# A change to a kernel

A Trainium2 kernel in Tile for eight cores. Each change is traced through the code before it is run; then its result is given, and at the end why.

## The inputs

From the reference program:

~~~python
D_MODEL = 2048
BATCH = 1
SEQ = 256
DEPTH = 1
EPS = 1e-6
N_BRANCH = 3
BRANCH_WIDTH = D_MODEL // 4
SGU_GROUPS = 8
SGU_GROUP_DIM = BRANCH_WIDTH // SGU_GROUPS
SGU_CHUNK = 128
MOBA_HEADS = 8
MOBA_HEAD_DIM = BRANCH_WIDTH // MOBA_HEADS
MOBA_BLOCK = 256
MOBA_TOPK = 3
MOBA_QBLOCK = 64
POOL_WINDOWS = (2, 4, 8, 16)
POOL_GROUPS = 4
POOL_GROUP_DIM = BRANCH_WIDTH // POOL_GROUPS
IN_SPLIT_POINTS = tuple(BRANCH_WIDTH * i for i in range(1, 7))
IN_WIDTH = 6 * BRANCH_WIDTH + N_BRANCH * D_MODEL
D_FF = 11 * D_MODEL // 4
CONV_WIDTH = 3
N_MOD = 6
kernel_name = "hybrid_sgu_moba_pool_block"
_first_inputs = setup_float32
_narrow_inputs = setup_float32
~~~

The reference program's inputs, by name, type and shape, before any split over the cores:

~~~text
x: bfloat16 [1, 256, 2048]
c: bfloat16 [1, 2048]
g_pre_mix: bfloat16 [1, 2048]
g_post_mix: bfloat16 [1, 2048]
g_pre_ffn: bfloat16 [1, 2048]
g_post_ffn: bfloat16 [1, 2048]
w_ada: bfloat16 [1, 2048, 12288]
b_ada: bfloat16 [1, 12288]
w_in: bfloat16 [1, 2048, 9216]
b_in: bfloat16 [1, 9216]
sgu_norm_g: bfloat16 [1, 512]
sgu_w: bfloat16 [1, 8, 128, 128]
sgu_b: bfloat16 [1, 8, 128]
pool_w: bfloat16 [1, 4, 128, 128]
pool_scale: bfloat16 [1, 512]
w_sgu_out: bfloat16 [1, 512, 2048]
w_moba_out: bfloat16 [1, 512, 2048]
w_pool_out: bfloat16 [1, 512, 2048]
w_out: bfloat16 [1, 2048, 2048]
w_up: bfloat16 [1, 2048, 11264]
w_conv: bfloat16 [1, 3, 11264]
b_conv: bfloat16 [1, 11264]
w_down: bfloat16 [1, 5632, 2048]
~~~

## The kernel

This version passes the check below. Parts that the changes do not touch are left out, as marked.

~~~python
import ml_dtypes
import numpy as np
import concourse.bass as bass
from concourse import mybir
from concourse.kernels.custom_comms.operand import get_peer_info
from concourse.libnrt import PhysicalAddress, logical_to_physical_core_id
F32 = mybir.dt.float32
BF = mybir.dt.bfloat16
ACT = mybir.ActivationFunctionType
ALU = mybir.AluOpType
AX = mybir.AxisListType
EPS = 1e-6
ALL = ("core_a", "core_b", "hbm")
GROUPS = [list(range(8))]
def input_shard_spec():
    return {
        "w_sgu_out": (None, None, ALL),
        "w_moba_out": (None, None, ALL),
        "w_pool_out": (None, None, ALL),
        "w_out": (None, ALL, None),
        "w_down": (None, ALL, None),
        "sgu_w": (None, ALL, None, None),
        "sgu_b": (None, ALL, None),
        "sgu_norm_g": (None, ALL),
    }
def _const_tables():
    ident = np.eye(128, dtype=np.float32)
# ... lines 28 to 39 left out
    bf = ml_dtypes.bfloat16
    return ident.astype(bf), core.reshape(1024, 385).astype(bf)
def kernel(tc, ins, outs):
    nc = tc.nc
    V, S, G, T = nc.vector, nc.scalar, nc.gpsimd, nc.tensor
# ... lines 45 to 49 left out
    b_in, b_ada = ins["b_in"][0], ins["b_ada"][0]
    with (
        tc.sbuf_pool(name="sb", bufs=1) as sb,
        tc.sbuf_pool(name="wk", bufs=2) as wk,
        tc.sbuf_pool(name="wr", bufs=6) as wr,
        tc.sbuf_pool(name="wf", bufs=6) as wf,
        tc.sbuf_pool(name="wc", bufs=8) as wc,
        tc.psum_pool(name="ps", bufs=8) as pp,
    ):
        fixed, plan = [], []
        def bank(shape, dt=F32, name="bank"):
            if plan:
                return fixed_bank(plan.pop(0), shape, dt)
            return pp.tile(shape, dt, name=name, tag="bank")
        def fixed_bank(i, shape, dt=F32):
            t = fixed[i][:]
            if dt != F32:
                t = t.bitcast(dt)
            t = t[0 : shape[0], 0 : int(np.prod(shape[1:]))]
            return t if len(shape) == 2 else t.rearrange("p (a b) -> p a b", a=shape[1])
        chain, hold, win = [], [], [1200000]
        def load(out, in_, window=None):
            d = nc.sync.dma_start(out=out, in_=in_)
            size = 2 * int(np.prod(out.shape))
            window = window or win[0]
            i, total = len(chain), size
            while i and total + chain[i - 1][1] <= window:
                i -= 1
                total += chain[i][1]
            if i:
                tc.add_manual_dep(
# ... lines 81 to 84 left out
            if hold:
                tc.add_manual_dep(
# ... lines 87 to 89 left out
                )
            chain.append((d, size))
            return d
        bigA = sb.tile([128, 4096], BF, name="bigA")
        bigB = sb.tile([128, 4096], BF, name="bigB")
        xg = bigA[:].rearrange("p (r f) -> p r f", r=8)
        rs = [bigA[:, 2048 * h : 2048 * h + 2048].rearrange("p (r f) -> p r f", r=8) for h in range(2)]
        y_r = [
            [bigB[:, 512 * (4 * h + b) : 512 * (4 * h + b) + 512].rearrange("p (i f) -> p i f", i=4) for b in range(3)]
# ... lines 99 to 102 left out
        modg1 = sb.tile([128, 8, 4], F32, name="modg1")
        modg2a = sb.tile([128, 8, 2], F32, name="modg2a")
        modg2b = sb.tile([128, 8, 4], F32, name="modg2b")
        modg3 = sb.tile([128, 8, 2], F32, name="modg3")
        st_r = [sb.tile([128, 8, 6], F32, name=f"st_r{h}") for h in range(2)]
        pr_r = [sb.tile([128, 8, 64], BF, name=f"pr_r{h}") for h in range(2)]
        outs_sh = [bigA, bigB, modg1, modg2a, modg2b, modg3, *st_r, *pr_r]
        wa1 = [wr.tile([128, 8, 256], BF, name=f"wa1_{i}", tag="ring") for i in range(4)]
        wb = [sb.tile([128, 8, 384], BF, name=f"wb{i}", tag=f"wb{i}") for i in range(2)]
        wgt = [[sb.tile([128, 8, 256], BF, name=f"wgt{b}{kk}", tag=f"big{2 * b + kk}") for kk in range(2)] for b in range(3)]
        wbr = [sb.tile([128, 4, 256], BF, name=f"wbr{b}") for b in range(2)]
        wpo = sb.tile([128, 4, 256], BF, name="wpo")
        wou = sb.tile([128, 2, 2048], BF, name="wou", tag="wou")
        hT = sb.tile([128, 16, 256], BF, name="hT", tag="hT")
        xboth = sb.tile([128, 2, 256], BF, name="xboth")
        xres = [xboth[:, h, :] for h in range(2)]
        idt = sb.tile([128, 128], BF, name="idt")
        msk = sb.tile([128, 384], BF, name="msk")
        cort = sb.tile([128, 385], BF, name="cort")
        rows1 = sb.tile([128, 128], BF, name="rows1")
        rows2 = sb.tile([8, 704], BF, name="rows2")
        rows3 = sb.tile([9, 256], BF, name="rows3")
        sgw = sb.tile([128, 128], BF, name="sgw")
        plw = sb.tile([128, 4, 128], BF, name="plw")
        brow = sb.tile([1, 384], BF, name="brow")
        gbc = sb.tile([128, 64], BF, name="gbc")
        gp8 = sb.tile([8, 2, 256], BF, name="gp8")
        ident = idt[:]
        keep = msk[:, 0:128]
        dist = msk[:, 128:384]
        with tc.collective(replica_groups=GROUPS, shared_outs=[t[:] for t in outs_sh], sems=27) as cc, tc.manual_schedule():
            sem_i = [0]
            def send(pieces, dst, **pat):
                sem = cc.sems[sem_i[0]]
                sem_i[0] += 1
                total = 0
                for o, i in pieces:
                    total += cc.remote_dma_broadcast_einops(o, i, remote_sem=sem, **pat)
                cc.wait_inc(sem, total, acquire=[dst])
            def rows_of(ap):
                return ap.rearrange("(r p) -> r p", p=128)
            V.memset(rows1[:], 0.0)
            mhalf = sb.tile([128, 1], F32, name="mhalf")
            V.memset(mhalf[:], -0.5)
            eps = sb.tile([128, 1], F32, name="eps")
            V.memset(eps[:], EPS)
            ones = sb.tile([1, 128], BF, name="ones")
            V.memset(ones[:], 1.0)
            pid_sp = nc.sync.partition_id()
            first = sb.tile([1, 128], F32, name="first")
# ... lines 153 to 160 left out
            def load_k(t, w, kk, col, n):
                for j in range(2):
                    r0 = 1024 * kk + 512 * j
                    load(
                        t[:, 4 * j : 4 * j + 4, :],
                        w[r0 : r0 + 512, bass.ds(pid_sp * n + col, n)].rearrange("(k p) n -> p k n", p=128),
                    )
# ... lines 168 to 170 left out
            def load_up(i, js=(0, 1)):
                tags = {"A2": "wb0", "B2": "wb1", "A3": "hT", "B3": "wou"}
                for half, nm in ((0, "A"), (1, "B")):
                    key = f"{nm}{i}"
                    if key not in wu:
                        wu[key] = sb.tile([128, 4, 768 - 64 * half], BF, name="wu" + key, tag=tags.get(key, "wu" + key))
                for j in js:
                    for half, nm in ((0, "A"), (1, "B")):
                        r0 = 512 * i + 256 * j
                        load(
                            wu[f"{nm}{i}"][:, 2 * j : 2 * j + 2, 0:704],
                            w_up[r0 : r0 + 256, bass.ds(pid_sp * 704 + 5632 * half, 704)].rearrange(
                                "(k p) n -> p k n", p=128
                            ),
                        )
            def load_down(part):
                if part == 0:
                    load(wd[5][64:128, :], w_down[640:704, :])
                for n in range(2):
                    for i in range(5):
                        if (part == 0) != (n == 0 and i < 2):
                            continue
                        s = slice(1024 * n, 1024 * n + 1024)
                        load(wd[i][:, s], w_down[128 * i : 128 * i + 128, s])
                for kk in range(2 * part):
                    t = wr.tile([128, 8, 256], BF, name=f"wa3_{kk}", tag="ring")
                    load_k(t, w_ada, kk, 2048 * 5, 256)
                    wa3.append(t)
            def load_mixer(after):
                hold.append(after)
                for kk in range(2):
                    load_k(wb[kk], w_in, kk, 0, 384)
                load_gate(0)
                load(wpo[:], ins["w_pool_out"][0].rearrange("(g p) n -> p g n", p=128))
            def load_gate(b, kks=(0, 1)):
                for kk in kks:
                    load_k(wgt[b][kk], w_in, kk, 3072 + 2048 * b, 256)
            def load_out(after):
                hold.append(after)
                load_gate(2, (1,))
                win[0] = 850000
# ... lines 212 to 220 left out
            def load_ada2(after, ms):
                hold.append(after)
                for m in ms:
                    for kk in range(2):
                        t = wr.tile([128, 8, 256], BF, name=f"wa2_{m}{kk}", tag="ring")
                        load_k(t, w_ada, kk, 2048 * m, 256)
                        wa2.append(t)
                    if m == 2:
                        vector_loads()
# ... lines 230 to 236 left out
            pid_v = nc.vector.partition_id()
            grp = sb.tile([128, 16], F32, name="grp")
            V.tensor_reduce(grp[:, 0:16], ident.rearrange("p (t q) -> p t q", q=8), AX.X, ALU.add)
            blk = sb.tile([128, 16, 8], F32, name="blk")
            V.tensor_scalar(
                blk[:], grp[:, 0:16].rearrange("p (t o) -> p t o", o=1).broadcast_to([128, 16, 8]), 1.0 / 2048.0, None, ALU.mult
            )
            perm = sb.tile([128, 128], BF, name="perm")
            V.tensor_copy(perm[:].rearrange("p (t q) -> p t q", q=8), ident.rearrange("p (q t) -> p t q", q=8))
            sel = sb.tile([8, 16, 8], BF, name="sel")
            V.tensor_copy(sel[:], idt[0:8, 0:8].rearrange("p (o q) -> p o q", o=1).broadcast_to([8, 16, 8]))
            def rstd_of(var_ap, name):
                ve = wk.tile([128, 1], F32, name="ve", tag="ve_" + name)
                V.tensor_scalar(ve[:], var_ap, EPS, None, ALU.add)
                r = wk.tile([128, 1], F32, name=name, tag=name)
                G.tensor_tensor(r[:], ve[:], mhalf[:], ALU.pow)
                return r
            blk_ = blk[:].rearrange("p t q -> p (t q)")
            ss = sb.tile([128, 2], F32, name="ss")
            for h in range(2):
                junk = wk.tile([128, 256], BF, name="jk", tag="jk")
                S.activation(junk[:], xres[h], ACT.Square, accum_out=ss[:, h : h + 1])
            pm = bank([128, 2])
            T.matmul(pm[:], blk_, ss[:], start=True, stop=True)
            ve = sb.tile([128, 2], F32, name="ve2")
            V.tensor_scalar(ve[:], pm[:], EPS, None, ALU.add)
            rx = sb.tile([128, 2], F32, name="rx")
            G.tensor_tensor(rx[:], ve[:], mhalf[:, 0:1].broadcast_to([128, 2]), ALU.pow)
            px = bank([128, 2, 2, 128], BF)
            for h in range(2):
                xn = wk.tile([128, 256], BF, name="xn", tag="xn")
                V.tensor_scalar(xn[:], xres[h], rx[:, h : h + 1], None, ALU.mult)
                for e in range(2):
                    T.transpose(px[:, h, e, :], xn[:, 128 * e : 128 * e + 128], ident)
            xs = sb.tile([128, 512], BF, name="xs")
            for h, copy in enumerate((V.tensor_copy, S.copy)):
# ... lines 273 to 276 left out
            behind = sb.tile([1, 1], BF, name="behind")
            G.tensor_copy(behind[:], wa1[2][0:1, 7, 0:1])
            send([(xg, xs[:])], xg, repeat="R p f -> S p R f")
            tp = bank([128, 128], BF)
            T.transpose(tp[:], rows1[:], ident)
            vec = sb.tile([128, 56], F32, name="vec")
            V.tensor_copy(vec[:], tp[:, 0:56])
            gpre, psc, sgb, gpre2 = vec[:, 16:32], vec[:, 32:36], vec[:, 36:37], vec[:, 40:56]
            th = sb.tile([128, 16], F32, name="th")
            S.activation(th[:], vec[:, 0:16], ACT.Tanh, scale=0.5)
            cnd = sb.tile([128, 16], F32, name="cnd")
            V.scalar_tensor_tensor(cnd[:], th[:], 1.0, vec[:, 0:16], ALU.add, ALU.mult)
            cond = sb.tile([128, 16], BF, name="cond")
            V.tensor_scalar(cond[:], cnd[:], 0.5, None, ALU.mult)
            t3 = bank([128, 2, 10], BF)
            for e in range(2):
                T.transpose(t3[:, e, 0:9], rows3[:, 128 * e : 128 * e + 128], idt[0:9, 0:9])
            vec3 = sb.tile([128, 9, 2], F32, name="vec3")
            V.tensor_copy(vec3[:].rearrange("p m e -> p e m"), t3[:, :, 0:9])
            bgh = sb.tile([128, 6], F32, name="bgh")
            V.tensor_scalar(bgh[:], vec3[:, 6:9, :].rearrange("p m e -> p (m e)"), 0.5, None, ALU.mult)
            pb = [sb.tile([128, 22, 64], BF, name=f"pb{h}") for h in range(2)]
            G.dma_start(out=brow[:], in_=b_in[bass.ds(pid_g * 384, 384)].rearrange("(o n) -> o n", o=1))
# ... lines 300 to 303 left out
            def warm_up(n):
                warm = bank([128, 256])
                for _ in range(n):
                    T.matmul(warm[:], ident, xs[:, 0:256], start=True, stop=True)
            def gemv(parts, dst, between=(), by_part=False):
                pm = bank([128, 2 * len(parts)])
                steps = [(kk, i) for kk in range(2) for i in range(len(parts))]
                if by_part:
                    steps.sort(key=lambda s: s[1])
                for n, (kk, i) in enumerate(steps):
                    for e in range(2):
                        for k in range(8):
                            T.matmul(
                                pm[:, 2 * i + e : 2 * i + e + 1],
                                parts[i][0][kk][:, k, 128 * e : 128 * e + 128],
                                cond[:, 8 * kk + k : 8 * kk + k + 1],
                                start=(n, e, k) == (0, 0, 0),
                                stop=(n, e, k) == (len(steps) - 1, 1, 7),
                            )
                    if n < len(between):
                        between[n]()
                for i, (tiles, m) in enumerate(parts):
                    d = V.tensor_tensor(dst[:, 2 * i : 2 * i + 2], pm[:, 2 * i : 2 * i + 2], vec3[:, m, :], ALU.add)
                return d
            ml1 = sb.tile([128, 4], F32, name="ml1")
            load_mixer(gemv([((wa1[0], wa1[2]), 0), ((wa1[1], wa1[3]), 1)], ml1))
            send([(modg1[:], ml1[:])], modg1[:], repeat="R p f -> S p R f")
            G.iota(
                dist, [[1, 256]], base=-128, channel_multiplier=-1, allow_small_or_imprecise_dtypes=True
            )
            G.affine_select(
# ... lines 335 to 340 left out
            def mask_loads():
                for n in range(2):
                    nc.sync.dma_start(
                        out=(sgw, plw)[n][:],
                        in_=(ins["sgu_w"][0, 0], ins["pool_w"][0].rearrange("g (p r) d -> (g p) r d", r=4))[n],
                    )
            def vector_loads():
                for n in range(2):
                    nc.sync.dma_start(out=gp8[:, n, :], in_=ins[("g_post_mix", "g_post_ffn")[n]][0].rearrange("(q f) -> q f", q=8))
                nc.sync.dma_start(
                    out=rows2[0:6, :],
                    in_=ins["w_conv"][0].rearrange("v (a n) -> (v a) n", a=2)[:, bass.ds(pid_sp * 704, 704)],
                )
                nc.sync.dma_start(
                    out=rows2[6:8, :], in_=ins["b_conv"][0].rearrange("(a n) -> a n", a=2)[:, bass.ds(pid_sp * 704, 704)]
                )
            warm_up(20)
            a1 = sb.tile([128, 8, 2], F32, name="a1")
# ... lines 359 to 369 left out
            sec = [sb.tile([128, 6, 64], BF, name=f"sec{h}") for h in range(2)]
            qT = sb.tile([64, 256], BF, name="qT")
            kT = sb.tile([64, 256], BF, name="kT")
            gu_g = [sb.tile([128, 64], F32, name=f"gug{h}") for h in range(2)]
            gu_b = [sb.tile([128, 64], F32, name=f"gub{h}") for h in range(2)]
            gvv = [sb.tile([128, 2, 64], F32, name=f"gvv{h}") for h in range(2)]
            rot = (pid_v * 6) % 8
            rot_s = (nc.scalar.partition_id() * 6) % 8
            def project():
                pts = [bank([128, 384]) for _ in range(2)]
                for g in range(4):
                    for h in range(2):
                        for k in range(4 * g, 4 * g + 4):
                            T.matmul(
                                pts[h][:], hT[:, k, 128 * h : 128 * h + 128], wb[k // 8][:, k % 8, :],
                                start=k == 0, stop=False,
                            )
                        if g == 3:
                            T.matmul(pts[h][:], ones[:], brow[:], start=False, stop=True)
                return pts
            def deal(h, pt):
                p6 = pt[:].rearrange("p (s n) -> p s n", n=64)
                d = V.tensor_copy(pb[h][:, bass.ds(rot + 8, 6), :], p6)
                S.copy(pb[h][:, bass.ds(rot_s, 6), :], p6)
                send(
                    [(pr_r[h][:], pb[h][:, 8:16, :].rearrange("p s f -> p (s f)"))], pr_r[h][:],
                    rearrange="R p (S f) -> S p R f",
                )
                return d
            def sections(h):
                for s in (1, 0, 2, 3, 5, 4):
# ... lines 401 to 405 left out
                    if h == 1 and s == 0:
                        u = sec[h][:, 0:2, :]
                        ge = wf.tile([128, 2, 2, 64], F32, name="ge", tag="f1k")
# ... lines 409 to 417 left out
            def sgu_stats(h):
                st = sb.tile([128, 6], F32, name=f"st{h}")
                d = V.bn_stats(st[:], gvv[h][:, 1, :])
                send([(st_r[h][:], st[:])], st_r[h][:], repeat="R p f -> S p R f")
                return d
            def sgu_gates(h):
                V.tensor_tensor(gu_g[h][:], gvv[h][:, 0, :], gbc[:], ALU.mult)
                V.tensor_scalar(gu_b[h][:], gvv[h][:, 0, :], sgb, None, ALU.mult)
            def share_y(h, b, src):
                send([(y_r[h][b], src)], y_r[h][b], repeat="R (p i) f -> S (R p) i f", sizes={"i": 4, "p": 16})
            def qk(h):
                tok = slice(128 * h, 128 * h + 128)
                pq = bank([128, 128], BF)
                T.transpose(pq[:], sec[h][:, 2:4, :].rearrange("p s n -> p (s n)"), ident)
                V.tensor_scalar(qT[:, tok], pq[0:64, :], 0.125, None, ALU.mult)
                V.tensor_copy(kT[:, tok], pq[64:128, :])
            def pool_branch(h):
                po = bank([64, 128])
                if h == 0:
                    T.matmul(po[:], sec[0][:, 5, :], cort[:, 0:128], start=True, stop=True)
                else:
                    T.matmul(po[:], sec[0][:, 5, :], cort[:, 128:256], start=True, stop=False)
                    T.matmul(po[:], sec[1][:, 5, :], cort[:, 256:384], start=False, stop=True)
                yp = sb.tile([64, 128], BF, name=f"yp{h}")
                V.tensor_copy(yp[:], po[:])
                share_y(h, 2, yp[:])
            def moba_scores(h):
                n = 128 * (h + 1)
                sc = bank([128, 256])
                T.matmul(sc[:, 0:n], qT[:, 128 * h : 128 * h + 128], kT[:, 0:n], start=True, stop=True)
                lg = wf.tile([128, 256], F32, name="lg", tag="f1k")
                V.scalar_tensor_tensor(lg[:, 0:n], dist[:, 256 - n : 256], slope[:, 0:1], sc[:, 0:n], ALU.mult, ALU.add)
                mx = wk.tile([128, 1], F32, name="mx", tag="mx")
                V.tensor_reduce(mx[:], lg[:, 0:n], AX.X, ALU.max, negate=True)
                ex = wf.tile([128, 256], F32, name="ex", tag="f1k")
                sm = wk.tile([128, 1], F32, name="sm", tag="sm")
                S.activation(ex[:, 0:n], lg[:, 0:n], ACT.Exp, bias=mx[:, 0:1], accum_out=sm[:])
                return ex, sm
            def moba_probs(h, ex, sm):
                return probs_turn(h, probs_norm(h, ex, sm))
            def probs_norm(h, ex, sm):
                n = 128 * (h + 1)
                ri = wk.tile([128, 1], F32, name="ri", tag="ri")
                V.reciprocal(ri[:], sm[:])
                pr = wk.tile([128, 256], BF, name="pr", tag="pr")
                V.tensor_scalar(pr[:, 0:n], ex[:, 0:n], ri[:, 0:1], None, ALU.mult)
                return pr
            def probs_turn(h, pr):
                ptp = bank([128, 2, 128], BF)
                for a in range(h + 1):
                    T.transpose(ptp[:, a, :], pr[:, 128 * a : 128 * a + 128], ident)
                pT = wk.tile([128, 2, 128], BF, name="pT", tag="pT")
                V.tensor_copy(pT[:, 0 : h + 1, :], ptp[:, 0 : h + 1, :])
                return pT
            def moba_values(h, pT):
                ov = bank([64, 128])
                for a in range(h + 1):
                    T.matmul(ov[:], sec[a][:, 4, :], pT[:, a, :], start=a == 0, stop=a == h)
                ym = sb.tile([64, 128], BF, name=f"ym{h}")
                V.tensor_copy(ym[:], ov[:])
                share_y(h, 1, ym[:])
            def sgu_rstd(h):
                mv = wk.tile([128, 2], F32, name="mv", tag="mv")
                V.bn_aggr(mv[:], st_r[h][:].rearrange("p r f -> p (r f)"))
                return mv, rstd_of(mv[:, 1:2], "rv")
            def sgu_norm(h, mv, r):
                vn = wk.tile([128, 64], BF, name="vn", tag="vn")
                V.tensor_scalar(vn[:], gvv[h][:, 1, :], mv[:, 0:1], r[:, 0:1], ALU.subtract, ALU.mult)
                return vn
            def sgu_mix(h, vn):
                mx = bank([128, 64])
                T.matmul(mx[:], sgT[:], vn[:], start=True, stop=True)
                y1 = wk.tile([128, 64], F32, name="y1", tag="y1")
                V.tensor_tensor(y1[:], mx[:], gu_g[h][:], ALU.mult)
                y2 = wk.tile([128, 64], BF, name="y2", tag="y2")
                V.tensor_tensor(y2[:], y1[:], gu_b[h][:], ALU.add)
                return y2
            def sgu_send(h, y2):
                yt = bank([64, 128], BF)
                T.transpose(yt[:], y2[:], ident)
                ys = sb.tile([64, 128], BF, name=f"ys{h}")
                d = V.tensor_copy(ys[:], yt[:])
                share_y(h, 0, ys[:])
                return d
            gt = [sb.tile([128, 2, 256], BF, name=f"gt{b}") for b in range(3)]
            def gate(b, c, h0=0, nh=2):
                for _ in gate_steps(b, c, h0, nh):
                    pass
            def gate_steps(b, c, h0, nh):
                tok = slice(128 * h0, 128 * (h0 + nh))
                pg = bank([128, 128 * nh])
                for k in range(16):
                    T.matmul(
                        pg[:], wgt[b][k // 8][:, k % 8, 128 * c : 128 * c + 128], hT[:, k, tok], start=k == 0, stop=k == 15
                    )
                    if k == 7:
                        yield
                S.activation(gt[b][:, c, tok], pg[:], ACT.Tanh, bias=bgh[:, 2 * b + c : 2 * b + c + 1], scale=0.5)
                yield
            plT = sb.tile([128, 4, 128], BF, name="plT")
            wpp = sb.tile([128, 4, 256], BF, name="wpp")
            sgT = sb.tile([128, 128], BF, name="sgT")
            slope = sb.tile([128, 1], F32, name="slope")
            def sgu_weights():
                tq = bank([128, 128], BF)
                T.transpose(tq[:], sgw[:], ident)
                V.tensor_tensor(sgT[:], tq[:], keep, ALU.mult)
            def pool_transposes():
                tl = bank([128, 4, 128], BF)
                for i in range(4):
                    T.transpose(tl[:, i, :], plw[:, i, :], ident)
                for g in range(4):
                    s = slice(32 * g, 32 * g + 32)
                    V.tensor_scalar(plT[:, :, s], tl[:, :, s], psc[:, g : g + 1], None, ALU.mult)
            def pool_weights():
                for i2 in range(2):
                    pw = bank([128, 2, 256])
                    for i in range(2):
                        for g in range(4):
                            T.matmul(
                                pw[32 * g : 32 * g + 32, i, :],
                                plT[:, 2 * i2 + i, 32 * g : 32 * g + 32],
                                wpo[:, g, :],
                                start=True,
                                stop=True,
                                tile_position=(0, 32 * g),
                            )
                    S.copy(wpp[:, 2 * i2 : 2 * i2 + 2, :], pw[:])
            mg = [sb.tile([128, 2, 128], BF, name=f"mg{h}") for h in range(2)]
            def merge(h):
                tok = slice(128 * h, 128 * h + 128)
                parts = []
                for b, w in enumerate((wbr[0], wbr[1], wpp)):
                    pb_ = bank([128, 2, 128])
                    for c in range(2):
                        for i in range(4):
# ... lines 554 to 556 left out
                    parts.append((pb_, wf.tile([128, 2, 128], F32, name=f"mg{b}", tag="f1k")))
                yield
                for b, (pb_, t) in enumerate(parts):
                    if b == 2:
                        V.tensor_tensor(parts[0][1][:], parts[0][1][:], parts[1][1][:], ALU.add)
                        yield
                    V.scalar_tensor_tensor(t[:], gt[b][:, :, tok], 1.0, pb_[:], ALU.add, ALU.mult)
                yield
                V.tensor_tensor(mg[h][:], parts[0][1][:], parts[2][1][:], ALU.add)
                yield
            evac = []
            def partial_out(h, lhs, rhs, nk, scale, between=()):
                sbp = wk.tile([128, 2048], BF, name="sbp", tag="sbp")
                sem = cc.sems[sem_i[0]]
                sem_i[0] += 1
                total = 0
                for n, (c0, c1) in enumerate(((0, 512), (512, 1024), (1024, 1536), (1536, 1792), (1792, 2048))):
                    po = bank([128, c1 - c0])
                    for k in range(nk):
                        T.matmul(po[:], lhs(k), rhs(k, c0, c1), start=k == 0, stop=k == nk - 1)
                    o = sbp[:, c0:c1]
                    if n in (1, 4):
                        d = V.tensor_scalar(o, po[:], scale, None, ALU.mult)
                    else:
                        evac.append(S.activation(o, po[:], ACT.Copy, scale=scale))
                    if n < len(between):
                        between[n]()
                    total += cc.remote_dma_broadcast_einops(
                        rs[h][c0 // 16 : c1 // 16], o, remote_sem=sem,
                        rearrange="R (S t) (q f) -> S (q t) R f", sizes={"t": 16, "q": (c1 - c0) // 256},
                    )
                cc.wait_inc(sem, total, acquire=[rs[h]])
                return d
            def w_out_half(h, between=()):
                return partial_out(h, lambda k: mg[h][:, k, :], lambda k, c0, c1: wou[:, k, c0:c1], 2, 0.5, between)
            def spread(src, name):
                mb = wk.tile([128, 2, 16, 8], BF, name="mb", tag="mb")
                pb_ = bank([128, 2, 128])
                for e in range(2):
                    V.tensor_copy(mb[:, e], src[:, :, e].rearrange("p (o r) -> p o r", o=1).broadcast_to([128, 16, 8]))
                    T.matmul(pb_[:, e, :], mb[:, e].rearrange("p t r -> p (t r)"), ident, start=True, stop=True)
                return pb_[:].rearrange("p e d -> p (e d)")
            gpb = [sb.tile([128, 256], F32, name=f"gpb{i}") for i in range(2)]
            gg1, gg2 = gpb
            ml2a = sb.tile([128, 2], F32, name="ml2a")
            ml2b = sb.tile([128, 4], F32, name="ml2b")
            ml3 = sb.tile([128, 2], F32, name="ml3")
            cw = sb.tile([128, 44], F32, name="cw")
            def small_tables():
                for i in range(2):
                    pb_ = bank([128, 256])
                    T.matmul(pb_[:], sel[:].rearrange("p t q -> p (t q)"), gp8[:, i, :], start=True, stop=True)
                    S.copy(gpb[i][:], pb_[:])
            def tap_tables():
                tw = bank([128, 6, 8], BF)
                for i in range(5):
                    T.transpose(tw[:, i, :], rows2[:, 128 * i : 128 * i + 128], idt[0:8, 0:8])
                T.transpose(tw[0:64, 5, :], rows2[:, 640:704], idt[0:8, 0:8])
                cw3 = cw[:].rearrange("p (v i) -> p v i", i=11)
                for a in range(2):
                    V.tensor_copy(cw3[:, :, 6 * a : 6 * a + 5], tw[:, 0:5, a::2].rearrange("p i v -> p v i"))
                    V.tensor_copy(cw3[64 * a : 64 * a + 64, :, 5], tw[0:64, 5, a::2])
            def reduced(r, between=lambda: None):
                py = bank([128, 256])
                for k in range(8):
                    if k == 2:
                        between()
                    T.matmul(py[:], perm[:], r[:, k, :], start=k == 0, stop=k == 7)
                return py
            x2 = [sb.tile([128, 256], F32, name=f"x2_{h}") for h in range(2)]
            def square_sum(src, name):
                junk = wk.tile([128, 256], BF, name="jk", tag="jk")
                s = wk.tile([128, 1], F32, name="s", tag="s_" + name)
                S.activation(junk[:], src, ACT.Square, accum_out=s[:])
                return s
            def token_mean(s, name, h=0):
                pm = bank([128, 1])
                T.matmul(pm[:], blk_, s[:], start=True, stop=True)
                if h or name == "r3":
                    sd = wk.tile([128, 1], F32, name="sd", tag="sd_" + name)
                    S.activation(sd[:], pm[:], ACT.Sqrt, bias=eps[:, 0:1])
                    r = wk.tile([128, 1], F32, name=name, tag=name)
                    V.reciprocal(r[:], sd[:])
                    return r
                return rstd_of(pm[:], name)
            hs_ready = {}
            def middle(h):
                py = reduced(rs[h])
                s = square_sum(py[:], "r1")
                yield
                r = token_mean(s, "r1", h)
                yield
                t = wf.tile([128, 256], F32, name="t1", tag="f1k")
                V.tensor_tensor(t[:], py[:], gg1[:], ALU.mult)
                V.scalar_tensor_tensor(x2[h][:], t[:], r[:, 0:1], xres[h], ALU.mult, ALU.add)
                s = square_sum(x2[h][:], "r2")
                yield
                r = token_mean(s, "r2", h)
                yield
                hb = wk.tile([128, 256], BF, name="hb", tag="hb")
                V.tensor_scalar(hb[:], x2[h][:], r[:, 0:1], None, ALU.mult)
                pt = bank([128, 2, 128], BF)
                for e in range(2):
                    T.transpose(pt[:, e, :], hb[:, 128 * e : 128 * e + 128], ident)
                yield
                hs = sb.tile([128, 256], BF, name=f"hs{h}")
                hs_ready[h] = V.tensor_copy(
                    hs[:].rearrange("p (e q t) -> p e q t", e=2, q=8), pt[:].rearrange("p e (t q) -> p e q t", q=8)
                )
                send([(h2g[h], hs[:])], h2g[h], repeat="R p f -> S p R f")
                yield
            a2 = sb.tile([128, 8, 2], F32, name="a2")
            h2T = sb.tile([128, 16, 256], BF, name="h2T")
            def modulate(h, ks=range(16)):
                for k in ks:
                    q, e = k // 2, k % 2
                    o = h2T[:, k, 128 * h : 128 * h + 128].rearrange("p (r t) -> p r t", r=8)
                    i = h2g[h][:, :, 128 * e + 16 * q : 128 * e + 16 * q + 16]
                    sc, sh = a2[:, q, e : e + 1], modg2b[:, q, 2 + e : 3 + e]
                    if k % 3 == 1 or k == 3:
                        S.activation(o, i, ACT.Identity, bias=sh, scale=sc)
                    else:
                        V.tensor_scalar(o, i, sc, sh, ALU.mult, ALU.add)
            actT = sb.tile([128, 6, 256], BF, name="actT")
            G.memset(actT[0:64, 5, :], 0.0)
            zs = sb.tile([128, 11, 258], BF, name="zs")
# ... lines 683 to 686 left out
            def tails(i, js=(0, 1)):
                for j in js:
                    G.tensor_copy(wu[f"A{i}"][:, 2 * j : 2 * j + 2, 704:768], wu[f"B{i}"][:, 2 * j : 2 * j + 2, 640:704])
            def up(h, i, tiles=order, js=(0, 1)):
                wl, wr_ = wu[f"A{i}"], wu[f"B{i}"]
                tok = slice(128 * h, 128 * h + 128)
                for t in tiles:
                    s = slot[t]
                    o = pz[h][s // 4][:, s % 4, :]
                    for kk in [2 * j + d for j in js for d in range(2)]:
                        k = 4 * i + kk
                        w = wl[:, kk, 128 * t : 128 * t + 128] if t < 6 else wr_[:, kk, 128 * t - 768 : 128 * t - 640]
                        T.matmul(
                            o, w, h2T[:, k, tok], start=k == 0 and s % 4 == 0, stop=k == 15 and s in (3, 7, 10)
                        )
            def conv(h, tiles):
                c0 = 128 * h
                accs = []
                for i in tiles:
                    b, j = slot[i] // 4, slot[i] % 4
                    if j == 0:
                        n = min(4, 11 - 4 * b)
                        S.copy(zs[:, 4 * b : 4 * b + n, 2 + c0 : 130 + c0], pz[h][b][:, 0:n, :])
                    acc = wc.tile([128, 128], F32, name="acc", tag="acc")
                    S.activation(
                        acc[:], pz[h][b][:, j, :], ACT.Identity, bias=cw[:, 33 + i : 34 + i], scale=cw[:, 22 + i : 23 + i]
                    )
                    accs.append(acc)
                for tap in (1, 0):
                    for i, acc in zip(tiles, accs):
                        V.scalar_tensor_tensor(
                            acc[:],
                            zs[:, slot[i], tap + c0 : tap + 128 + c0],
                            cw[:, 11 * tap + i : 11 * tap + i + 1],
                            acc[:],
                            ALU.mult,
                            ALU.add,
                        )
                return accs
            def glu(h, i, ga, va):
                tok = slice(128 * h, 128 * h + 128)
                gl = wk.tile([128, 128], F32, name="gl", tag="gl")
                if i == 5:
                    S.activation(gl[64:128, :], ga[0:64, :], ACT.Gelu_apprx_tanh)
                    G.tensor_tensor(actT[64:128, 5, tok], gl[64:128, :], ga[64:128, :], ALU.mult)
                else:
                    S.activation(gl[:], ga[:], ACT.Gelu_apprx_tanh)
                    G.tensor_tensor(actT[:, i, tok], gl[:], va[:], ALU.mult)
            def finish_up(h, chunks, between=lambda b: None):
                acc, ready = {}, []
                for t in order:
                    for c, js in chunks:
                        up(h, c, (t,), js)
                    if slot[t] in (3, 7, 10):
                        if slot[t] == 3:
                            between(-1)
                        us = order[slot[t] // 4 * 4 : slot[t] + 1]
                        for g in (us,) if len(us) == 3 else (us[:2], us[2:]):
                            for u, a in zip(g, conv(h, g)):
                                acc[u] = a
                            between(slot[g[-1]])
                            while ready:
                                glu(h, *ready.pop(0))
                            for u in g:
                                if u == 5:
                                    ready.append((5, acc[5], None))
                                elif u > 5:
                                    ready.append((u - 6, acc[u - 6], acc[u]))
                while ready:
                    glu(h, *ready.pop(0))
            def run(*generators):
                for g in generators:
                    next(g)
            mask_loads()
            pts = project()
            hold.append(deal(0, pts[0]))
            load_gate(1)
            load_gate(2, (0,))
# ... lines 765 to 794 left out
            m0, m1 = merge(0), merge(1)
            run(m0)
            vn1 = sgu_norm(1, *nv1)
            gate(0, 0, 1, 1)
            run(m0, m0, m0)
            w_out_half(0)
            load_ada2(evac[1], (4, 3))
# ... lines 802 to 809 left out
            mid0, mid1 = middle(0), middle(1)
            run(mid0)
            moba_values(1, pT1)
            g10 = gate_steps(1, 0, 1, 1)
            run(g10, mid0)
            load_up(0, (0,))
            V.tensor_tensor(gg1[:], spread(modg2a, "g1"), gg1[:], ALU.mult)
            run(g10, mid0)
            def fill0():
                gate(1, 1, 1, 1)
                run(mid0)
            def fill1():
                g20 = gate_steps(2, 0, 1, 1)
                run(g20, mid0, g20, mid0)
            g2b = gemv([((wa2[2], wa2[3]), 4), ((wa2[4], wa2[5]), 3)], ml2b, (fill0, fill1), by_part=True)
            send([(modg2b[:], ml2b[:])], modg2b[:], repeat="R p f -> S p R f")
            hold.append(g2b)
            load_up(0, (1,))
            load_up(1)
            fixed.extend(pp.tile([128, 512], F32, name=f"fix{i}", tag="bank") for i in range(8))
            plan.extend([0, 1, 2, 3, 7, 0, 1, 3, 2, 7, 0, 7, 3, 7, 4, 0, 5, 6, 7, 4, 1, 2, 3, 0, 5, 6, 7, 4, 1, 2])
            pz.append([fixed_bank(i, [128, 4, 128]) for i in (4, 5, 6)])
            pz.append([fixed_bank(i, [128, 4, 128]) for i in (1, 2, 3)])
            gate(2, 1, 1, 1)
            V.scalar_tensor_tensor(
                a2[:], modg2b[:, :, 0:2], 1.0, gpre2.rearrange("p (r e) -> p r e", e=2), ALU.add, ALU.mult
            )
            tails(0, (0,))
            modulate(0, range(4))
            run(m1, m1)
            up(0, 0, js=(0,))
            run(m1, m1)
            S.activation(first[0:1, 0:1], ones[0:1, 0:1], ACT.Sqrt)
            for i in range(6):
                wd.append(sb.tile([128, 2048], BF, name=f"wd{i}", tag=f"big{i}"))
            tails(0, (1,))
            hold.append(w_out_half(1, (lambda: modulate(0, range(4, 6)), lambda: modulate(0, range(6, 8)), tap_tables)))
            load_up(2)
            load_up(3)
# ... lines 849 to 853 left out
            up(0, 1, js=(0,))
            run(mid1)
            up(0, 1, order[:7], js=(1,))
            run(mid1, mid1)
            tails(2, (0,))
            up(0, 1, order[7:], js=(1,))
            up(0, 2, order[:5], js=(0,))
            run(mid1)
            S.activation(first[0:1, 0:1], ones[0:1, 0:1], ACT.Gelu_apprx_tanh)
            tails(2, (1,))
            up(0, 2, order[5:], js=(0,))
            up(0, 2, order[:2], js=(1,))
            run(mid1)
            up(0, 2, order[2:6], js=(1,))
            tails(3, (0,))
            run(mid1)
            tails(3, (1,))
            load_down(1)
            up(0, 2, order[6:], js=(1,))
            up(0, 3, [t for t in order if t != 5] + [5], js=(0,))
            finish_up(0, ((3, (1,)),), lambda u: u in (-1, 1, 3) and modulate(1, {-1: range(4), 1: range(4, 9), 3: range(9, 16)}[u]))
            up(1, 0)
            up(1, 1)
            finish_up(1, ((2, (0, 1)), (3, (0, 1))))
            S.activation(first[0:1, 0:1], ones[0:1, 0:1], ACT.Sqrt)
            def down(h, between=()):
                tok = slice(128 * h, 128 * h + 128)
                def lhs(k):
                    return actT[:, k, tok]
                def rhs(k, c0, c1):
                    return wd[k][:, c0:c1]
                partial_out(h, lhs, rhs, 6, 1.0, between)
            def collect(h):
                sem = cc.sems[sem_i[0]]
                sem_i[0] += 1
                for arm in tc.SwitchCoreId([mybir.EngineType.Pool, mybir.EngineType.SP]):
                    rank = arm.logical % 8
                    chip = arm.logical - rank
                    def core(r):
                        return PhysicalAddress.from_phys(
                            logical_to_physical_core_id(chip + r, arm.node_id_4), node_id=arm.node_id_4
                        )
                    if rank:
                        to = get_peer_info(arm.pa, core(0))
                        cc.remote_dma(
                            og[h][:, rank, :], og[h][:, 0, :], remote_sem=sem,
                            pid=to.peer_pid, routing_id=to.peer_routing_id, dma_engine_mask=to.peer_dma_mask,
                        )
                    else:
                        total = sum(bin(get_peer_info(core(r), arm.pa).peer_dma_mask).count("1") for r in range(1, 8))
                        cc.wait_inc(sem, total, acquire=[og[h]])
                        nc.sync.dma_start(
                            out=outs[0][0, 128 * h : 128 * h + 128, :].rearrange("(r t) (q f) -> (t q) r f", t=16, q=8),
                            in_=og[h],
                        )
            def finish(h, between=lambda: None):
                py = reduced(rs[h], between)
                s = square_sum(py[:], "r3")
                yield
                t = wf.tile([128, 256], F32, name="t3", tag="f1k")
                V.tensor_tensor(t[:], py[:], gg2[:], ALU.mult)
                r = token_mean(s, "r3")
                yield
                ob = og[h][:, 0, :]
                V.scalar_tensor_tensor(ob, t[:], r[:, 0:1], x2[h][:], ALU.mult, ALU.add)
                collect(h)
                yield
            fin0 = finish(0)
            fin1 = finish(1, lambda: next(fin0))
            def gate3():
                gemv([((wa3[0], wa3[1]), 5)], ml3)
                send([(modg3[:], ml3[:])], modg3[:], repeat="R p f -> S p R f")
            def nothing():
                pass
            down(0, (gate3,))
            down(1, (nothing, nothing, lambda: V.tensor_tensor(gg2[:], spread(modg3, "g2"), gg2[:], ALU.mult)))
            next(fin0)
            next(fin1)
            next(fin0)
            next(fin1)
            next(fin1)
~~~

## The check

Each version is built for the chip and then run in the instruction-level simulator with its race detector on. The run must end, and the outputs must be finite and agree with the reference within bounds. A version can fail by a data race, a semaphore race, a deadlock, NaN or inf, wrong values, a read of memory that it has not written, or a refusal by the build. The simulator fills memory that was never written with NaN and refuses most reads of bytes that still belong to an earlier tile. Tile gives a tile its slot at its first write; tiles of one tag take their slots in the order in which the code first writes them, while other ready work may be reordered; a deadlock over slots is found when the kernel is built.

## Change 1, to the kernel above

~~~diff
--- before.py
+++ after.py
@@ -130,7 +130,7 @@
         ident = idt[:]
         keep = msk[:, 0:128]
         dist = msk[:, 128:384]
-        with tc.collective(replica_groups=GROUPS, shared_outs=[t[:] for t in outs_sh], sems=27) as cc, tc.manual_schedule():
+        with tc.collective(replica_groups=GROUPS, shared_outs=[t[:] for t in outs_sh], sems=30) as cc, tc.manual_schedule():
             sem_i = [0]
             def send(pieces, dst, **pat):
                 sem = cc.sems[sem_i[0]]
@@ -243,6 +243,9 @@
             )
             perm = sb.tile([128, 128], BF, name="perm")
             V.tensor_copy(perm[:].rearrange("p (t q) -> p t q", q=8), ident.rearrange("p (q t) -> p t q", q=8))
+            place = sb.tile([128, 16, 15], BF, name="place")
+            V.memset(place[:], 0.0)
+            V.tensor_reduce(place[:, :, 7], ident.rearrange("p (r t) -> p t r", r=8), AX.X, ALU.max)
             sel = sb.tile([8, 16, 8], BF, name="sel")
             V.tensor_copy(sel[:], idt[0:8, 0:8].rearrange("p (o q) -> p o q", o=1).broadcast_to([8, 16, 8]))
             def rstd_of(var_ap, name):
@@ -565,11 +568,13 @@
                 V.tensor_tensor(mg[h][:], parts[0][1][:], parts[2][1][:], ALU.add)
                 yield
             evac = []
-            def partial_out(h, lhs, rhs, nk, scale, between=()):
+            def stacked(h, c0, c1):
+                return bigA[:, 2048 * h + c0 : 2048 * h + c1]
+            def partial_out(h, lhs, rhs, nk, scale, between=(), stack=True):
                 sbp = wk.tile([128, 2048], BF, name="sbp", tag="sbp")
-                sem = cc.sems[sem_i[0]]
-                sem_i[0] += 1
-                total = 0
+                sems = [cc.sems[sem_i[0]], cc.sems[sem_i[0] + stack]]
+                sem_i[0] += 1 + stack
+                totals = [0, 0]
                 for n, (c0, c1) in enumerate(((0, 512), (512, 1024), (1024, 1536), (1536, 1792), (1792, 2048))):
                     po = bank([128, c1 - c0])
                     for k in range(nk):
@@ -581,11 +586,21 @@
                         evac.append(S.activation(o, po[:], ACT.Copy, scale=scale))
                     if n < len(between):
                         between[n]()
-                    total += cc.remote_dma_broadcast_einops(
-                        rs[h][c0 // 16 : c1 // 16], o, remote_sem=sem,
-                        rearrange="R (S t) (q f) -> S (q t) R f", sizes={"t": 16, "q": (c1 - c0) // 256},
-                    )
-                cc.wait_inc(sem, total, acquire=[rs[h]])
+                    g = int(stack and n == 4)
+                    if stack:
+                        totals[g] += cc.remote_dma_broadcast_einops(
+                            stacked(h, c0, c1), o, remote_sem=sems[g], rearrange="R (S t) f -> S (R t) f", sizes={"t": 16}
+                        )
+                    else:
+                        totals[g] += cc.remote_dma_broadcast_einops(
+                            rs[h][c0 // 16 : c1 // 16], o, remote_sem=sems[g],
+                            rearrange="R (S t) (q f) -> S (q t) R f", sizes={"t": 16, "q": (c1 - c0) // 256},
+                        )
+                if stack:
+                    cc.wait_inc(sems[0], totals[0], acquire=[stacked(h, 0, 1792)])
+                    cc.wait_inc(sems[1], totals[1], acquire=[stacked(h, 1792, 2048)])
+                else:
+                    cc.wait_inc(sems[0], totals[0], acquire=[rs[h]])
                 return d
             def w_out_half(h, between=()):
                 return partial_out(h, lambda k: mg[h][:, k, :], lambda k, c0, c1: wou[:, k, c0:c1], 2, 0.5, between)
@@ -616,12 +631,12 @@
                 for a in range(2):
                     V.tensor_copy(cw3[:, :, 6 * a : 6 * a + 5], tw[:, 0:5, a::2].rearrange("p i v -> p v i"))
                     V.tensor_copy(cw3[64 * a : 64 * a + 64, :, 5], tw[0:64, 5, a::2])
-            def reduced(r, between=lambda: None):
+            def reduced(h):
                 py = bank([128, 256])
-                for k in range(8):
-                    if k == 2:
-                        between()
-                    T.matmul(py[:], perm[:], r[:, k, :], start=k == 0, stop=k == 7)
+                for q in range(8):
+                    T.matmul(
+                        py[:], place[:, :, 7 - q : 15 - q], stacked(h, 256 * q, 256 * q + 256), start=q == 0, stop=q == 7
+                    )
                 return py
             x2 = [sb.tile([128, 256], F32, name=f"x2_{h}") for h in range(2)]
             def square_sum(src, name):
@@ -641,7 +656,7 @@
                 return rstd_of(pm[:], name)
             hs_ready = {}
             def middle(h):
-                py = reduced(rs[h])
+                py = reduced(h)
                 s = square_sum(py[:], "r1")
                 yield
                 r = token_mean(s, "r1", h)
@@ -827,7 +842,7 @@
             load_up(0, (1,))
             load_up(1)
             fixed.extend(pp.tile([128, 512], F32, name=f"fix{i}", tag="bank") for i in range(8))
-            plan.extend([0, 1, 2, 3, 7, 0, 1, 3, 2, 7, 0, 7, 3, 7, 4, 0, 5, 6, 7, 4, 1, 2, 3, 0, 5, 6, 7, 4, 1, 2])
+            plan.extend([0, 1, 2, 3, 7, 0, 1, 3, 2, 7, 0, 7, 3, 7, 4, 0, 5, 6, 7, 4, 1, 2, 3, 0, 7, 5, 4, 6, 1, 2])
             pz.append([fixed_bank(i, [128, 4, 128]) for i in (4, 5, 6)])
             pz.append([fixed_bank(i, [128, 4, 128]) for i in (1, 2, 3)])
             gate(2, 1, 1, 1)
@@ -882,7 +897,7 @@
                     return actT[:, k, tok]
                 def rhs(k, c0, c1):
                     return wd[k][:, c0:c1]
-                partial_out(h, lhs, rhs, 6, 1.0, between)
+                partial_out(h, lhs, rhs, 6, 1.0, between, h == 1)
             def collect(h):
                 sem = cc.sems[sem_i[0]]
                 sem_i[0] += 1
@@ -906,8 +921,21 @@
                             out=outs[0][0, 128 * h : 128 * h + 128, :].rearrange("(r t) (q f) -> (t q) r f", t=16, q=8),
                             in_=og[h],
                         )
-            def finish(h, between=lambda: None):
-                py = reduced(rs[h], between)
+            def finish(h):
+                if h:
+                    py = reduced(h)
+                else:
+                    sums = []
+                    for g in range(2):
+                        acc = wf.tile([128, 256], F32, name="acc8", tag="f1k")
+                        V.tensor_tensor(acc[:], rs[h][:, 4 * g, :], rs[h][:, 4 * g + 1, :], ALU.add)
+                        V.tensor_tensor(acc[:], acc[:], rs[h][:, 4 * g + 2, :], ALU.add)
+                        sums.append(wk.tile([128, 256], BF, name=f"sum{g}", tag=f"sum{g}"))
+                        V.tensor_tensor(sums[g][:], acc[:], rs[h][:, 4 * g + 3, :], ALU.add)
+                    yield
+                    py = bank([128, 256])
+                    for g in range(2):
+                        T.matmul(py[:], perm[:], sums[g][:], start=g == 0, stop=g == 1)
                 s = square_sum(py[:], "r3")
                 yield
                 t = wf.tile([128, 256], F32, name="t3", tag="f1k")
@@ -919,16 +947,16 @@
                 collect(h)
                 yield
             fin0 = finish(0)
-            fin1 = finish(1, lambda: next(fin0))
+            fin1 = finish(1)
             def gate3():
                 gemv([((wa3[0], wa3[1]), 5)], ml3)
                 send([(modg3[:], ml3[:])], modg3[:], repeat="R p f -> S p R f")
             def nothing():
                 pass
             down(0, (gate3,))
-            down(1, (nothing, nothing, lambda: V.tensor_tensor(gg2[:], spread(modg3, "g2"), gg2[:], ALU.mult)))
+            def fin0_sums():
+                V.tensor_tensor(gg2[:], spread(modg3, "g2"), gg2[:], ALU.mult)
+                next(fin0)
+            down(1, (lambda: next(fin0), nothing, fin0_sums, lambda: next(fin0)))
             next(fin0)
-            next(fin1)
-            next(fin0)
-            next(fin1)
-            next(fin1)
+            run(fin1, fin1, fin1)
~~~

### Trace

1. Hunks in order.
 - `sems=27` becomes `sems=30`.
 - New sb tile `place` [128,16,15] BF, written by a memset and a `tensor_reduce` max.
 - `partial_out` gains `stack`, two semaphores, and destination `stacked(h, c0, c1)` in `bigA`.
 - `reduced(h)` uses `place` and `stacked`; `middle` calls it.
 - The tail of `plan` changes from `0, 5, 6, 7, 4, 1, 2` to `0, 7, 5, 4, 6, 1, 2`.
 - `down` passes `h == 1` as `stack`.
 - `finish(0)` adds on Vector into `acc8` (tag f1k) and `sum0`/`sum1` (wk), with one more yield.
 - The ending calls `fin0` from inside `down(1)`, then `run(fin1, fin1, fin1)`.

2. Semaphore count. `partial_out` runs four times: two `w_out_half`, `down(0)`, `down(1)`. With `sem_i[0] += 1 + stack` three of them take one more, so use grows by 3, matching 27 to 30. With `stack=False` both list entries name the same semaphore, and only `sems[0]` is counted and waited for. Every core takes the same indices in the same order, and none is used twice.

3. Do the two waits cover the pieces? For n=0..3 `g` is 0, columns 0..1792; for n=4 `g` is 1, columns 1792..2048. The acquires are `stacked(h, 0, 1792)` and `stacked(h, 1792, 2048)`. In `reduced`, q=0 reads 0:256, q=3 reads 768:1024, q=6 reads 1536:1792, q=7 reads 1792:2048. No read straddles the split. Each semaphore collects only its own pieces, so a late piece of group 1 cannot fill the count of group 0.

4. Layout. `"R (S t) f -> S (R t) f"` with t=16 puts sender R's row 16S+t into partition 16R+t of core S. `share_y` also places R in the partition dim, as `(R p)`. Senders write disjoint 16-partition strips.

5. `place`. `ident` column 16r+t is viewed as [p,t,r]; the max over r gives 1 at `place[p,t,7]` exactly when p%16 == t. The slice `7 - q : 15 - q` is 7:15 for q=0, 4:12 for q=3, 0:8 for q=7, always inside 15. Index 7 sits at j=q, so output row 8t+q sums stacked rows with p%16 == t: all eight R. The old form had `perm` moving row (q t) to (t q) and added over r. Both give row (t q), columns 256q+f of the token, so `xres` and the later unpacking still match. Zeros elsewhere come from the memset, so nothing unwritten is read; the other q add exact zeros.

6. Are the operands legal? Stationary [128,16,8] with steps 15 and 1 has 128 columns. The Trainium skill's SBUF page describes operands as 4-D patterns with partitions from dim 0, and this one keeps that; bf16 starts at any multiple of 2 bytes. Whether the builder takes an unmerged stationary is not shown: `spread` merges its own, but that one is contiguous. The reduce writes BF, yet by `ALU.max`, which accumulates no rounding. The Vector adds have both inputs in SBUF from partition 0. `sums` and `perm` are both BF. These look legal, with the stationary shape as a residual doubt.

7. Bank plan, by hand. `gate(2,1,1,1)` takes 0; merge(1) takes 1,2,3; `w_out_half(1)` takes 7,0,1, `tap_tables` 3, then 2,7; `middle(1)` takes 0,7,3,7; that is 14. `down(0)` takes 4, the gemv in gate3 takes 0, then 5,6,7,4: 20. The old tail needs 5 + spread + four more = 10, total 30, so the left-out lines there take none.

8. The new tail is 1,2,3,0,7,5,4,6,1,2. `down(1)` n=0 takes 1; its callback takes none (sums only). n=1 takes 2. n=2 takes 3; `fin0_sums` takes 0 for `spread` and 7 for `py`. n=3 takes 5; its callback takes 4 for `token_mean`. n=4 takes 6. `fin1` takes 1 and 2. Ten entries, all consumed. Does any bank still hold a live value? `py` in 7 is read by Square and by the `t3` multiply before the next owner, and there is none. Bank 1 is reused after the n=0 evacuation; bank 2 after n=1. All are views of `fixed` tiles, so overlapping accesses are tracked and same-bank pairs of engines serialized.

9. Generator steps. `fin0` yields four times: sums, square, mean, end. Calls: callback 0, `fin0_sums`, callback 3, and the bare `next(fin0)`: four. `fin1` skips the inner yield and has three, matched by the `run`. `gg2` is multiplied inside `fin0_sums`, before callback 3 reads it. `between` in `down(1)` has four entries, below five.

10. Deadlock? In callback 0 Vector reads `rs[0]` and so waits for every core's `down(0)`. Those pieces precede `down(1)` on every core and need nothing from it. `spread(modg3, ...)` needs gate3's sends, issued inside `down(0)`. Vector stalled at the sums only delays the n=1 evacuation. No cycle forms across cores.

11. Remote write over a pending read? `down(0)` overwrites the bytes that `middle(0)` read through `stacked(0)` on another core. A sender needs `h2g[0]` from that core, whose `hs` follows its `reduced(0)` matmuls. The same chain through `h2g[1]` guards `down(1)`. `w_out_half` touches the same total half of `bigA` as before. The placement of `og` is left out, so it is not guessed at; a peer's `og[0]` write still follows receipt of all `down(0)` pieces, core 0's included.

12. Slots. f1k has six; `acc8` twice and `t3` twice follow tiles whose readers were all issued earlier. `sum0`/`sum1` are each written once.

13. Space. Growth is 480 for `place` plus 2×2×512=2048: 2528 bytes. The visible sum before it:
 - shared 19200, ring 24576, wb 12288, big 24576, wbr/wpo/wou/hT/xboth 23552;
 - small inputs through `ones`/`first` about 7950, wu 23552;
 - tables and `pb` about 8250, projection through mg/ys/ym/yp about 13650;
 - gpb, x2, hs, h2T, actT, zs and small about 22380, wk about 16500, f1k 6144, wc 4096.
 This gives about 206700. With the growth and roughly 1400 for padding to 32 bytes it is about 210600, against about 208 KiB. It fits by about 2.3 KB, though left-out lines may hold small tiles, so an exact total cannot be formed.

14. Accuracy. `acc` is F32; only two bf16 roundings enter before a F32 matmul sum. That is no coarser than the bf16 partials themselves.

15. Weighing. No fault was established. The riskiest access is the new split receive into `stacked`, closed by `cc.wait_inc(sems[1], totals[1], acquire=[stacked(h, 1792, 2048)])` beside its 0..1792 twin. Remaining doubts are the three-dim stationary and the thin SBUF margin, both build refusals. The forecast is that the version should pass.

Verdict before the run: it passes the check (chance of passing: 80 in 100).

### Result

The version was refused by the build.

~~~text
AssertionError: matmul: the stationary operand (lhsT) lowers to [[240, 128], [15, 16], [1, 8]], which must be a [K, M] pattern with exactly one free dimension (got 3 dims including the partition dim); slice or rearrange lhsT so its free dims merge (the compiler back end: "RHS AP can only have one free dimension")
~~~

## Trying a fix

Step 6 left this shape as a doubt. `place` is [128, 16, 15], so one partition row holds 240 elements, and `place[:, :, 7 - q : 15 - q]` in `reduced` takes 8 of every 15. That gives the message's [15, 16] and [1, 8]. Merging them would need a step of 8 between groups, not 15, so this new `lhsT` keeps two free dimensions where exactly one is allowed. A repair must supply the same 128 columns as one run: for each q, a one at column 8t+q where p%16 == t. With groups of 8, the ones sit at flat positions 8t+7, and the flat slice from 7-q to 135-q moves them to 8t+q. The slice for q=0 ends at 135, so a seventeenth group of zeros is needed. Eight separate tables would also do, but take 2048 bytes per partition.

~~~diff
--- before.py
+++ after.py
@@ -244,7 +244,8 @@
             perm = sb.tile([128, 128], BF, name="perm")
             V.tensor_copy(perm[:].rearrange("p (t q) -> p t q", q=8), ident.rearrange("p (q t) -> p t q", q=8))
-            place = sb.tile([128, 16, 15], BF, name="place")
+            place = sb.tile([128, 17, 8], BF, name="place")
             V.memset(place[:], 0.0)
-            V.tensor_reduce(place[:, :, 7], ident.rearrange("p (r t) -> p t r", r=8), AX.X, ALU.max)
+            V.tensor_reduce(place[:, 0:16, 7], ident.rearrange("p (r t) -> p t r", r=8), AX.X, ALU.max)
+            place_ = place[:].rearrange("p t j -> p (t j)")
             sel = sb.tile([8, 16, 8], BF, name="sel")
             V.tensor_copy(sel[:], idt[0:8, 0:8].rearrange("p (o q) -> p o q", o=1).broadcast_to([8, 16, 8]))
@@ -636,5 +637,5 @@
                 for q in range(8):
                     T.matmul(
-                        py[:], place[:, :, 7 - q : 15 - q], stacked(h, 256 * q, 256 * q + 256), start=q == 0, stop=q == 7
+                        py[:], place_[:, 7 - q : 135 - q], stacked(h, 256 * q, 256 * q + 256), start=q == 0, stop=q == 7
                     )
                 return py
~~~

The stationary now has step 1 and count 128 in its only free dimension. Each slice stays inside 136 written elements and holds exactly the 16 columns of ones at 8t+7, so the sums keep their rows. The tile shrinks from 480 to 272 bytes. The bank plan, the semaphore count of 30 and the split waits are unchanged and traced clean. The refusal came before any run, so a space overrun or a race could still be hidden, which keeps the chance below certainty. Chance of passing: 80 in 100.

The patched version passed the check.

The run confirms that the 136-element table with flat slices cures the fault for the check: the build accepts the stationary and the outputs agree with the reference. The patched version was not run on a chip. The patch adds no order and gives up nothing of the change; each output row still sums the eight senders. The printed code shows no second operand of this shape. The bank plan and the split waits passed as parts of the whole, not alone.

## Why change 1 failed

The message itself is the source of the deciding rule: a stationary operand is a [K, M] pattern, and its free dimensions have to lower to one. Two free dimensions such as these, [15, 16] and [1, 8], merge only when the outer step equals the inner count times the inner step. Every `q` gives the same steps and counts and moves only the offset, so no trip of the loop would be accepted. Before the change `reduced` passed `perm[:]`, which has one free dimension.

On a chip. The build refuses this version, so no program exists and nothing reaches a chip.

The trace in hindsight. Step 6 went wrong. It asked whether the builder takes "an unmerged stationary", set aside the merge in `spread` because that tile is contiguous, and left the shape as "a residual doubt". The doubt named the right place but was left open. It leaned on the SBUF page's 4-D operand layout, which describes operands in general and does not grant a stationary two free dimensions. The printed code pointed the other way: `spread` writes `mb[:, e].rearrange("p t r -> p (t r)")`, `small_tables` writes `sel[:].rearrange("p t q -> p (t q)")`, and `blk_` is flattened before use. Other stationaries, such as `hT[:, k, ...]` and `perm[:]`, have one free dimension without a `rearrange`. The step could have computed that this slice cannot be flattened. Step 15 then called the split receive the riskiest access and forecast a pass, while the operand that the build refused stood among its remaining doubts.

Step 13's total of about 210600 bytes rests on rounded groups and a guessed padding, so its 2.3 KB margin was not established. The patched version shows that a `place` of 272 bytes fits; whether 480 would fit was not shown.

To carry over. When a change passes a sliced multi-dimensional tile as a matmul's stationary operand, write out its steps and counts and check that the free dimensions merge into one. A `rearrange` that flattens the other multi-dimensional operands of this kind in the kernel is a sign to do that arithmetic.
